# A change to a kernel

A Trainium2 kernel in raw Bass. Each change is traced through the code before it is run; then its result is given, and at the end why.

## The inputs

From the reference program:

~~~python
D_MODEL = 2048
BATCH = 1
SEQ = 256
DEPTH = 1
HEAD_DIM = 64
ATTN_WIDTH = D_MODEL // 2
N_Q_HEADS = ATTN_WIDTH // HEAD_DIM
N_KV_HEADS = N_Q_HEADS // 4
GQA_GROUP = N_Q_HEADS // N_KV_HEADS
N_BRANCH = 3
CMP_LEN = 32
CMP_STRIDE = 16
CMP_OVERLAP = CMP_LEN // CMP_STRIDE
SLC_LEN = 64
SLC_TOPK = 16
WINDOW = 512
Q_BLOCK = 64
CONV_CHANNELS = D_MODEL - ATTN_WIDTH
CONV_TAPS = 31
D_MIX = ATTN_WIDTH + CONV_CHANNELS
D_FF = ((8 * D_MODEL // 3 + 255) // 256) * 256
FFN_CONV_TAPS = 3
N_BUCKETS = 32
MAX_DISTANCE = 128
NORM_EPS = 1e-6
NEG_INF = -1e30
Q_COLS = ATTN_WIDTH
KV_COLS = N_BRANCH * 2 * N_KV_HEADS * HEAD_DIM
GATE_COLS = N_BRANCH * N_Q_HEADS
CONV_IN_COLS = 2 * CONV_CHANNELS
IN_COLS = Q_COLS + KV_COLS + GATE_COLS + CONV_IN_COLS
CHUNK = 64
Q_BLOCK_2 = 128
EPS = 1e-6
NEG_INF_2 = -1e30
MLA_HEADS = 16
MLA_Q_RANK = 768
MLA_KV_RANK = 512
MLA_NOPE = 128
MLA_ROPE = 64
MLA_V = 128
MLA_QK = MLA_NOPE + MLA_ROPE
ROPE_THETA = 10000.0
DIFF_HEADS = 8
def setup_inputs(seed=0):
    out = dict(first_inputs(seed))
    for name, value in second_inputs(seed + 1).items():
        if name != "x":
            out[name + "_2"] = value
    return out
def setup_inputs(seed=0):
    import zlib
    import numpy as np
    out = dict(_drawn_inputs(seed))
    spreads = {}
    factors = {'mix_norm_g': 3.949,
     'conv_b': 4.287,
     'conv_ln_g': 4.081,
     'conv_ln_b': 8.0,
     'ffn_norm_g': 3.248,
     'ffn_conv_b': 6.289,
     'attn_norm_g_2': 3.416,
     'b_gate_2': 21.687,
     'q_norm_g_2': 8.0,
     'kv_norm_g_2': 8.0,
     'lambda_k2_2': 4.734,
     'diff_norm_g_2': 24.047,
     'ffn_norm_g_2': 11.922,
     'final_norm_g_2': 21.855}
    for name, (base, spread) in spreads.items():
        noise = np.random.default_rng([zlib.crc32(name.encode()), seed]).standard_normal(out[name].shape)
        drawn = base * np.exp(spread * noise) if base else spread * noise
        out[name] = __import__('jax').numpy.asarray(drawn.astype(out[name].dtype))
    for name, factor in factors.items():
        out[name] = (out[name] * factor).astype(out[name].dtype)
    return out
~~~

## The kernel

This version passes the check below. Parts that the changes do not touch are left out, as marked.

~~~python
import math
from contextlib import ExitStack
import numpy as np
import concourse.bass as bass
from concourse import mybir
T = 256
D = 2048
P = 128
KT = D // P
QB = T // P
HD = 64
NQ, NKV = 16, 4
GRP = NQ // NKV
NBR = 3
# ... lines 15 to 23 left out
NBKT, MAXD = 32, 128
DFF = 5632
FT = DFF // P
FTAPS = 3
EPS = 1e-6
NEG = -1e30
RQ, RKV = 768, 512
QT, KVT = RQ // P, RKV // P
# ... lines 32 to 35 left out
DH = 8
# ... lines 37 to 39 left out
LAM0 = 0.8 - 0.6 * math.exp(0.0)
# ... lines 41 to 45 left out
VEC = {}
# ... lines 47 to 55 left out
NVEC = _n
VT = -(-NVEC // P)
CST = {}
# ... lines 59 to 61 left out
    CST[_name] = (_n, _n + _cols)
    _n += _cols
NCST = _n
# ... lines 65 to 79 left out
VEC_LOADS = sum((VEC_END - 1) // P - r // P + 1 for r, VEC_END in zip(VEC.values(), [*list(VEC.values())[1:], NVEC]))
LINKS_A = {}
LINKS_V = dict.fromkeys(UPS, 0) | {"up1_0": 4, "down1_0": 4, "up1_1": 4, "down1_1": 4, "up1_2": 4, "mla": 6, "mla_proj": 2, "diff": 11, "diff_proj": 5, "up2_0": 4, "down2_0": 4, "up2_1": 4, "down2_1": 4, "up2_2": 4}
STAT = 6
ROOT = {0: 1, "conv": 2, 1: 3, 2: 4, 3: 5, "latent": 6, "heads": 7, 4: 7 + DH, 5: 8 + DH}
# ... lines 85 to 103 left out
    before = sum(transfers(ph, k) for k in range(j + 1) if slot_of(ph, k)[0] == s)
    return i * (16 * RAWS[ph][s]) + 16 * (RAW0[ph][s] + before)
class Chain:
    def __init__(self, eng, sem):
        self.eng, self.sem, self.at, self.k, self.i, self.per = eng, sem, 0, 0, None, 0
    def link(self, ins):
        ins.then_inc(self.sem, 1)
        self.k += 1
        self.wait()
    def wait(self):
        at = self.at + self.k
        self.eng.wait_ge(self.sem, at if self.i is None else self.i * self.per + at)
    def wait_for(self, sem, value):
        self.eng.wait_ge(sem, value)
    def enter(self, i, per):
        self.at, self.k, self.i, self.per = self.at + self.k, 0, i, per
    def leave(self, steps, name=""):
        assert self.k == self.per, f"{name}: {self.k} links in a step, {self.per} declared"
        self.at, self.k, self.i = self.at + steps * self.per, 0, None
# ... lines 123 to 159 left out
def program(nc, A, cst_d, out):
# ... lines 161 to 165 left out
    with ctx:
# ... lines 167 to 169 left out
        def sem(name):
            if name not in sems:
                sems[name] = ctx.enter_context(nc.semaphore(name))
            return sems[name]
# ... lines 174 to 179 left out
        hp = sb("hp", [P, KT, 2 * T], f32r)
# ... lines 181 to 183 left out
        cst = sb("cst", [P, NCST])
        vec = sb("vec", [P, VT * P])
# ... lines 186 to 188 left out
        small = sb("small", [P, 136])
        banks = ctx.enter_context(nc.psum_tensor("banks", [P, 8, 512], f32))
        bias_d = nc.dram_tensor("bias_by_distance", (NQ, 3 * P), f32, kind="Internal").ap()
        def c_(name, rows=P, a=0, b=None):
            lo, hi = CST[name]
            return cst[0:rows, lo + a:hi if b is None else lo + b]
        ident, ones = c_("ident"), c_("ones")
        def area(at, *shape):
            n = int(np.prod(shape))
            v = arena[:, at:at + n]
            if len(shape) == 1:
                return v
            names = "abcde"[:len(shape)]
            return v.rearrange(f"p ({' '.join(names)}) -> p {' '.join(names)}", **dict(zip(names, shape)))
# ... lines 203 to 208 stand in the diff
        def spare(at, *shape):
            n = int(np.prod(shape))
            v = hp_f[:, at:at + n]
            return v if len(shape) == 1 else v.rearrange("p (a b) -> p a b", b=shape[1])
# ... lines 213 to 216 left out
        biasT = area(z, NQ, T); z += NQ * T
        kvT = area(z, NBR, 2, 2, T); kvflat = area(z, 4 * NBR, T); z += 4 * NBR * T
        Xc = area(z, 2, 2 * CSTR, CSTR); glu = area(z, 2, 2, T); z += 4 * T
        bias_row = area(z, 3 * P); z += 3 * P
# ... lines 221 to 265 left out
        out_tok = area(Z, QB, D)
        lat_units = [("latent", i, j) for i in range(2) for j in range(8)] + [("latent_last", 0, j) for j in range(4)] \
            + [("kpe", 0, j) for j in range(2)] + [("mla", 0, j) for j in range(5)]
        lat_n, lat_var, lat_root, lat_r = (small[:, 64 + 4 * j:68 + 4 * j] for j in range(4))
        neg_rq = small[:, 80:82]
        nv = area(NV0, 3, T)
        r_row = cst[:, CST["onehot"][0]:CST["onehot"][0] + T]
# ... lines 273 to 278 stand in the diff
            return vec[:, VEC[name] + k:VEC[name] + k + n]
        def lat_g(t):
            return vcol("q_norm_g_2", t) if t < QT else vcol("kv_norm_g_2", t - QT)
        def vdyn(name, e):
            return vec[:, ds(e + VEC[name], 1)]
        def tile(t, e):
            return t[:, ds(e, 1), :].rearrange("p a b -> p (a b)")
        def pair(b):
            return banks[:, b, :].rearrange("p (a n) -> p n a", a=2)
        def rows(ap, kt0, n, cols):
            return ap[kt0 * P:(kt0 + n) * P].rearrange("(k p) n -> p k n", p=P)[:, :, cols]
# ... lines 290 to 296 stand in the diff
        unit_used = sem("unit_used")
        chunk_out = sem("chunk_out")
        steps_v, steps_a, steps_g = sem("vector_steps"), sem("scalar_steps"), sem("pool_steps")
        def unit_words(ph, j):
            if ph == "mla" and j < 2:
                return 3 * 384
            return 3 * GC if ph in ("down1_2", "down2_2") else 4 * GC
# ... lines 304 to 311 stand in the diff
                for dst, src in parts:
                    sp.dma_start(dst(s), src).then_inc(raw_ready[s], 16)
            def view(k, n, a=0, b=None):
                return lambda s, k0=0, k1=None: w_raw[:, s, 0:k * n].rearrange("p (k n) -> p k n", n=n)[:, k0:k1, a:b]
# ... lines 316 to 320 left out
            def gemm(ph, w, k0, ktiles, col0):
                ku = ktiles // 4
                with sp.Fori(0, STEPS[ph]) as i:
                    for g in range(2):
                        col = sp.snap(i * (2 * GC) + (col0 + g * GC))
                        for u in range(4):
                            halves(ph, i, 4 * g + u, w, k0 + u * ku, ku, col)
            w_in = A["w_in"][0]
            for t in range(CT):
                for u in range(4):
# ... lines 331 to 336 stand in the diff
                        for kv, w1 in enumerate((w1k, w1v)):
                            sp.dma_start(w1[lo:hi_], A["cmp_w1"][0, kv].rearrange("(l d) j -> d l j", d=HD)).then_inc(loaded["cmp"], 16)
                            sp.dma_start(pos_rows[0:CLEN, kv, half, :], A["cmp_pos"][0, kv]).then_inc(loaded["cmp"], 16)
                            sp.dma_start(w2[lo:hi_, kv, :], A["cmp_w2"][0, kv]).then_inc(loaded["cmp"], 16)
# ... lines 341 to 406 left out
            for j, (b, q, _) in enumerate(PIECES):
                sp.wait_ge(sem("out_ready_a" if j % 2 else "out_ready_v"), j // 2 + 1)
                sp.dma_start(out[0].rearrange("(b p) d -> p b d", p=P)[:, b, q * 512:(q + 1) * 512],
                             out_tok[:, b, q * 512:(q + 1) * 512]).then_inc(sem("stored"), 16)
            sp.wait_ge(sem("stored"), 16 * len(PIECES))
        @block.scalar
        def _(act):
            at = Chain(act, steps_a)
            def link(ins):
                at.link(ins)
            act.dma_start(small[0:NBKT, 0:NQ], A["rel_bias"]).then_inc(loaded["bias_rows"], 16)
            def vec_load(name, ap):
                r, n, done = VEC[name], ap.shape[0], 0
# ... lines 420 to 426 stand in the diff
            for name in VEC:
                a = A[name]
                if len(a.shape) == 3:
# ... lines 430 to 433 left out
            assert vec_load.count == VEC_LOADS, vec_load.count
            def hi(ph, i, j):
                s, r = slot_of(ph, j)
                n = unit_words(ph, j)
                act.wait_ge(raw_ready[s], arrived(ph, i, j))
                act.wait_ge(unit_used, i * UPS[ph] + (U0[ph] + j + 1 - R + LEAD))
                nc.scalar.activation(w_hi[:, s, 0:n], w_raw[:, s, 0:n], ACT.Copy).then_inc(hi_ready, 1)
# ... lines 441 to 443 left out
            def stream(ph, mid=None, post=None, split=None, pre_next=True):
                def step(i, last):
# ... lines 446 to 451 left out
                    if not last:
                        for j in range(4):
                            hi(ph, i + 1, j)
# ... lines 455 to 458 left out
                with act.Fori(0, STEPS[ph] - 1) as i:
                    per = LINKS_A.get(ph, 0)
                    at.enter(i, per)
# ... lines 462 to 478 stand in the diff
            def tiny_root(count, src, dst):
                act.wait_ge(sem("variance"), count)
                nc.scalar.activation(dst, src, ACT.Sqrt).then_inc(sem("rooted"), 1)
            def finished(ph, p):
                k = CLOSING[ph]
                act.wait_ge(chunk_out, C0[ph] + 2 * p + 2 + LEAD)
                nc.scalar.activation(sq[:, 2 * p:2 * p + 2, :], x[:, 2 * p:2 * p + 2, :], ACT.Square).then_inc(sem("squares"), 1)
                for t in range(2 * p, 2 * p + 2):
                    if k == 3:
                        nc.scalar.activation(sq_g[:, t, :], x[:, t, :], ACT.Square, scale=vcol("final_norm_g", t)).then_inc(sem("squares_g"), 1)
                    dst = nrm[:, t, :] if k == 5 else (yp if k == 4 else hp)[:, t, 0:T]
                    nc.scalar.activation(dst, x[:, t, :], ACT.Copy, scale=vcol(GAIN[k], t)).then_inc(sem("gained"), 1)
            def closing(ph):
                n, nu = UPS[ph] * STEPS[ph], UPS[ph] // 2
                for m in range(4, n + 4):
                    if m < n:
                        hi(ph, m // UPS[ph], m % UPS[ph])
                    elif ph != "down2_2":
                        hi(FIRST[ph], 0, m - n)
                    if m % nu == 4 % nu and m >= nu + 4:
                        finished(ph, (m - 4) // nu - 1)
                finished(ph, 7)
# ... lines 501 to 509 stand in the diff
            for t in range(CT):
                ph, j = ("conv", 4 * t + 4) if t + 1 < CT else ("kv", 0)
                his(ph, 0, j, j + 2)
                if t:
                    glu_sigmoid(t - 1)
                his(ph, 0, j + 2, j + 4)
            his("kv", 0, 4, 6)
            glu_sigmoid(CT - 1)
            his("kv", 0, 6, 22)
# ... lines 519 to 526 left out
            nc.scalar.activation(conv_sq, conv_y, ACT.Square).then_inc(sem("conv_squares"), 1)
# ... lines 528 to 532 left out
            def exps(h):
                act.wait_ge(sem("nsa_max"), h + 1)
                e, m, l = S[h % 3 if h > 1 else 3 + h], m_nsa[h % 3], l_nsa[h % 3]
                for j, (lo, hi_) in enumerate(NSA_SEG):
                    ins = nc.scalar.activation(e[:, lo:hi_], e[:, lo:hi_], ACT.Exp, bias=m[:, j:j + 1], scale=-1.0,
                                               accum_out=l[:, j:j + 1])
                ins.then_inc(sem("nsa_exp"), 1)
            def turned(h):
                act.wait_ge(sem("nsa_turned"), h + 1)
                late, early = NSA_BANK[h % 3], NSA_BANK[h % 3] + 1
                nc.scalar.activation(ptA[h % 2], banks[:, late, :], ACT.Copy)
                nc.scalar.activation(ptB[h % 2][:, 0:256], banks[:, early, 0:256], ACT.Copy)
                nc.scalar.activation(ptB[h % 2][0:NCMP, 256:512], banks[0:NCMP, early, 256:512], ACT.Copy).then_inc(sem("nsa_pt"), 1)
            def y_hi(n):
                act.wait_ge(sem("nsa_pv"), n + 1)
                nc.scalar.activation(yp[:, n, 0:T], banks[:, 1, 0:T], ACT.Copy).then_inc(sem("nsa_hi"), 1)
# ... lines 549 to 557 left out
            nc.scalar.activation(yp[:, CT:KT, 0:T], conv_y, ACT.Copy).then_inc(sem("conv_hi"), 1)
# ... lines 559 to 574 left out
            def ffn(blk):
                for p, (t0, n) in enumerate(PARTS):
                    up = f"up{blk}_{p}"
                    done = (blk - 1) * FT // 2 + t0 // 2
                    def gate(i):
                        act.wait_ge(sem("ffn_gate"), i + (done + 1))
# ... lines 581 to 584 left out
                    else:
                        def tap(i, n, buf, dst, ch0):
                            act.wait_ge(sem("conv_in"), i * 2 + (2 * done + n + 1))
                            for c in range(2):
                                ch = i * 2 + (ch0 + t0 + c)
                                ins = nc.scalar.activation(dst[:, c, :], buf[:, c, FTAPS - 1:], ACT.Identity,
                                                           scale=vdyn("ffn_conv_w", ch + (FTAPS - 1) * 2 * FT),
                                                           bias=vdyn("ffn_conv_b", ch))
                            ins.then_inc(sem("conv_first"), 1)
                        def conv_step(i, last):
# ... lines 595 to 604 left out
                            act.wait_ge(sem("mid_ready"), i + (done + 1))
                            nc.scalar.activation(yp[:, ds(i * 2, 2), 0:T], ca, ACT.Copy).then_inc(sem("mid_hi"), 1)
# ... lines 607 to 619 left out
            def lat_pair(p):
                act.wait_ge(sem("latent_out"), p + 1)
                nc.scalar.activation(latsq[:, 2 * p:2 * p + 2, :], lat[:, 2 * p:2 * p + 2, :], ACT.Square).then_inc(sem("latent_squares"), 1)
# ... lines 623 to 629 left out
            act.wait_ge(sem("variance"), ROOT["latent"])
            nc.scalar.activation(lat_root, lat_var, ACT.Sqrt).then_inc(sem("rooted"), 1)
            act.wait_ge(sem("lambda_sums"), 1)
            nc.scalar.activation(small[:, 4:6], small[:, 2:4], ACT.Exp).then_inc(sem("lambda_exp"), 1)
            hi(*lat_units[26])
            def gate_sigmoid(ph, i, k0, dst):
                act.wait_ge(sem("gate_scaled"), i + (1 if ph == "mla" else 1 + STEPS["mla"]))
                for c in range(2):
                    nc.scalar.activation(tile(dst, i * 2 + c), gt[:, c, :], ACT.Sigmoid,
                                         bias=vdyn("b_gate_2", i * 2 + (k0 + c)))
            def soft2(name, scale, i):
                for a in range(2):
                    act.wait_ge(sem(name + "_max"), 2 * i + (a + 1))
                    for b in range(QB):
                        lo, hi_ = (0, P) if b == 0 else (P, 3 * P)
                        ins = nc.scalar.activation(S2[:, a, lo:hi_], S2[:, a, lo:hi_], ACT.Exp,
                                                   bias=small[:, 16 + 2 * a + b:17 + 2 * a + b],
                                                   scale=neg_rq[:, b:b + 1] if scale is None else scale,
                                                   accum_out=small[:, 24 + 2 * a + b:25 + 2 * a + b])
# ... lines 649 to 663 left out
            def diff(i, last):
# ... lines 665 to 670 left out
                nc.scalar.activation(o_sq, o_sb, ACT.Square).then_inc(sem("o_squares"), 1)
# ... lines 672 to 677 left out
                nc.scalar.activation(yp[:, ds(i * 2, 2), 0:T], o_sb, ACT.Copy).then_inc(sem("diff_hi"), 1)
# ... lines 679 to 686 left out
            tiny_root(ROOT[4], tiny(0), tiny(1))
            ffn(2)
            tiny_root(ROOT[5], tiny(0), tiny(1))
            act.wait_ge(sem("out_root"), 1)
            for j, (b, q, bank) in enumerate(PIECES):
                if j % 2:
                    act.wait_ge(sem("out_turned"), j + 1)
                    nc.scalar.activation(out_tok[:, b, q * 512:(q + 1) * 512], banks[:, bank, :], ACT.Copy, scale=tiny(2)[:, b:b + 1])\
                        .then_inc(sem("out_ready_a"), 1)
        @block.gpsimd
# ... lines 697 to 708 stand in the diff
                    nc.gpsimd.tensor_tensor(w_lo[:, s, 0:n], w_raw[:, s, 0:n], w_hi[:, s, 0:n].bitcast(f32), ALU.subtract)\
                        .then_inc(lo_ready[s], 1)
        @block.vector
        def _(dve):
            v = nc.vector
            at = Chain(dve, steps_v)
            link = at.link
# ... lines 716 to 721 left out
            def lows(ph, i, j0, j1):
                for j in range(j0, j1):
                    lo(ph, i, j)
# ... lines 725 to 728 left out
            def take(dst, b, rows=P):
                v.tensor_reduce(dst, pair(b)[0:rows], X, ALU.add).then_inc(chunk_out, 1)
# ... lines 731 to 782 left out
            def tiny_refine(count, var, root, dst):
                dve.wait_ge(sem("rooted"), count)
                link(v.reciprocal(dst, root))
                link(v.tensor_tensor(root, dst, dst, ALU.mult))
                link(v.scalar_tensor_tensor(root, root, -0.5, var, ALU.mult, ALU.mult))
                return v.scalar_tensor_tensor(dst, root, 1.5, dst, ALU.add, ALU.mult)
            def inverse_root(k):
                dve.wait_ge(sem("sums"), NTH[k] + 1)
                v.tensor_scalar(tiny(0), banks[:, STAT, 0:2], 1.0 / D, EPS, ALU.mult, ALU.add).then_inc(sem("variance"), 1)
                return tiny_refine(ROOT[2 if k == 3 else k], tiny(0), tiny(1), tiny(2))
            def spread(k, ph):
                link(inverse_root(k))
                r = [tiny(2)]
                if k == 3:
                    link(v.tensor_tensor(tiny(3), tiny(2), tiny(2), ALU.mult))
                    link(v.tensor_tensor(tiny(3), banks[:, STAT, 2:4], tiny(3), ALU.mult))
                    v.tensor_scalar(tiny(4), tiny(3), 1.0 / D, EPS, ALU.mult, ALU.add).then_inc(sem("variance"), 1)
# ... lines 800 to 811 left out
            def scaled(dst, count):
                at.wait_for(chunk_out, count)
                return v.tensor_tensor(dst, dst, bcast(r_row, 2), ALU.mult)
            def root_of(src, n, count, nv=nv):
                v.tensor_scalar(nv[:, 0, :], src, 1.0 / n, EPS, ALU.mult, ALU.add).then_inc(sem("variance"), 1)
                refine(count, nv)
            def refine(count, nv=nv):
                dve.wait_ge(sem("rooted"), count)
                link(v.reciprocal(nv[:, 2, :], nv[:, 1, :]))
# ... lines 821 to 861 stand in the diff
                    for c in range(2):
                        take(tile(dst, i * 4 + (c0 + c)), c0 + c)
                return run
# ... lines 865 to 877 left out
            def flipped(k):
                dve.wait_ge(sem("bias_flipped"), k + 1)
                v.tensor_scalar(biasT[:, 2 * k:2 * k + 2, :], banks[:, 4 + k % 2, :].rearrange("p (a n) -> p a n", a=2),
                                HD ** 0.5, None, ALU.mult)\
                    .then_inc(sem("bias_ready"), 1)
            def blocks(kv):
                src = kvT[:, 0, kv].rearrange("p a (n r) -> p (a n) r", r=CSTR)
                for o in range(2):
                    ins = v.tensor_tensor(Xc[:, o], src, posT[:, kv, o * CSTR:(o + 1) * CSTR].unsqueeze(1)
                                          .to_broadcast([P, 2 * CSTR, CSTR]), ALU.add)
                ins.then_inc(sem("blocks"), 1)
            def v_tokens(br):
                dve.wait_ge(sem("v_turned"), br + 1)
                v.tensor_copy(vtm[:, br], banks[:, 4, :].rearrange("p (k a n) -> p k a n", k=QB, a=2)).then_inc(sem("v_tok"), 1)
            for t in range(CT):
                if t >= 2:
                    taps(10 * t - 20, 10 * t - 15)
# ... lines 895 to 903 stand in the diff
                taps(60 + 10 * g, 65 + 10 * g)
                if g == 3:
                    dve.wait_ge(sem("hidden_mm"), 1)
# ... lines 907 to 934 left out
            v.memset(small[:, 6:7], 0.0).then_inc(sem("conv_done"), 1)
# ... lines 936 to 957 left out
            for g in range(4):
# ... lines 959 to 964 left out
                if g == 0:
                    v_tokens(1)
                    dve.wait_ge(sem("gates_turned"), 1)
                    v.tensor_copy(gtok, banks[:, 6, 64:64 + QB * NBR * NQ].rearrange("p (b n) -> p b n", b=QB)).then_inc(sem("gates_tok"), 1)
                    dve.wait_ge(sem("conv_sum"), 1)
                    link(v.tensor_scalar(nv_conv[:, 0, :], banks[:, 7, 0:T], 1.0 / CCH, None, ALU.mult))
                    v.tensor_tensor(conv_y, conv_y, bcast(nv_conv[:, 0, :], CT), ALU.subtract).then_inc(sem("conv_centred"), 1)
                    at.wait_for(sem("conv_centred"), 1)
                if g == 1:
                    dve.wait_ge(sem("gates_sigmoid"), 1)
                    g0 = gtok[:, 0, :].rearrange("p (h r) -> p h r", r=NBR)[:, :, 0]
                    link(v.tensor_scalar(g0, g0, c_("sees"), None, ALU.mult))
                    dve.wait_ge(sem("conv_sum"), 2)
                    v.tensor_scalar(nv_conv[:, 0, :], banks[:, 7, T:], 1.0 / CCH, EPS, ALU.mult, ALU.add).then_inc(sem("variance"), 1)
# ... lines 979 to 989 left out
                if g == 3:
                    lows("w_out_conv", 0, 0, 1)
                    dve.wait_ge(sem("conv_hi"), 1)
                    v.tensor_tensor(yp[:, CT:KT, T:], conv_y, yp[:, CT:KT, 0:T].bitcast(f32), ALU.subtract).then_inc(sem("mixed"), 1)
# ... lines 994 to 997 left out
            def conv_out(n):
                used("w_out_conv", 0, n + 1)
                v.tensor_tensor(x[:, n, :], banks[:, 0, n % 2 * T:(n % 2 + 1) * T], x[:, n, :], ALU.add).then_inc(chunk_out, 1)
# ... lines 1001 to 1024 left out
            def residual(c0):
                def run(i):
                    for c in range(c0, c0 + 2):
                        xt = tile(x, i * 4 + c)
                        link(v.tensor_tensor(xt, banks[:, c, 0:T], xt, ALU.add))
                        v.tensor_tensor(xt, banks[:, c, T:], xt, ALU.add).then_inc(chunk_out, 1)
# ... lines 1031 to 1033 left out
            def ffn(blk):
# ... lines 1035 to 1037 left out
                for p, (t0, n) in enumerate(PARTS):
                    up, down = f"up{blk}_{p}", f"down{blk}_{p}"
                    done = (blk - 1) * FT // 2 + t0 // 2
# ... lines 1041 to 1044 left out
                    def conv(i, n, buf, dst, ch0):
                        at_ch = [i * 2 + (ch0 + t0 + c) for c in range(2)]
                        dve.wait_ge(sem("conv_first"), i * 2 + (2 * done + n + 1))
# ... lines 1048 to 1055 left out
                    def conv_step(i, last):
# ... lines 1057 to 1065 left out
                        conv(i, 1, ug, cg, FT).then_inc(sem("ffn_gate"), 1)
                        if not last:
                            lows(up, nxt, 4, 5)
                        dve.wait_ge(sem("ffn_sigmoid"), i + (done + 1))
# ... lines 1070 to 1074 left out
                        dve.wait_ge(sem("mid_hi"), i + (done + 1))
                        v.tensor_tensor(mid[:, :, T:], ca, mid[:, :, 0:T].bitcast(f32), ALU.subtract).then_inc(sem("mid"), 1)
# ... lines 1077 to 1084 left out
                    def work(i):
                        dve.wait_ge(sem("ffn_sigmoid"), i + (done + 1))
# ... lines 1087 to 1090 left out
                        v.tensor_tensor(mid[:, :, T:], ca, mid[:, :, 0:T].bitcast(f32), ALU.subtract).then_inc(sem("mid"), 1)
                        at.wait_for(sem("mid"), i + (done + 1))
# ... lines 1093 to 1123 left out
                        v.scalar_tensor_tensor(x[:, t, :], x[:, t, :], vcol("final_norm_g", t), r_x, ALU.mult, ALU.mult)
# ... lines 1125 to 1134 left out
            v.tensor_scalar(lat_var, lat_var, EPS, None, ALU.add).then_inc(sem("variance"), 1)
# ... lines 1136 to 1162 left out
            def mla(i, last):
# ... lines 1164 to 1215 left out
                v.tensor_tensor(y[:, :, T:], banks[:, 5, :].rearrange("p (a n) -> p a n", a=2), y[:, :, 0:T].bitcast(f32),
                                ALU.subtract).then_inc(sem("mla_lo"), 1)
            loop("mla", mla)
            def project(ph, c0):
                def run(i):
                    for c in range(c0, c0 + 2):
                        take(tmp[:, c, :], c)
                    at.wait_for(chunk_out, i * 4 + (C0[ph] + c0 + 2 + LEAD))
# ... lines 1224 to 1233 left out
            def diff(i, last):
# ... lines 1235 to 1278 left out
                v.tensor_scalar(nv[:, 0, :], banks[:, 5, 0:T], 1.0 / (2 * P), EPS, ALU.mult, ALU.add).then_inc(sem("variance"), 1)
# ... lines 1280 to 1283 left out
                    ins = v.scalar_tensor_tensor(o_sb[:, c, :], o_sb[:, c, :], vcol("diff_norm_g_2", c), nv[:, 2, :], ALU.mult, ALU.mult)
# ... lines 1285 to 1289 left out
                v.tensor_tensor(y[:, :, T:], o_sb, y[:, :, 0:T].bitcast(f32), ALU.subtract).then_inc(sem("diff_mixed"), 1)
# ... lines 1291 to 1294 left out
            def split_merged(i):
                m, h = merged[:, ds(i * 4, 4), :], hp[:, ds(i * 4, 4), :]
                link(v.tensor_copy(h[:, :, 0:T], m))
                v.tensor_tensor(h[:, :, T:], m, h[:, :, 0:T].bitcast(f32), ALU.subtract).then_inc(sem("merged_lo"), 1)
# ... lines 1299 to 1310 left out
        def _(pe):
            mm = nc.tensor.matmul
            def turn(dst, src, rows=P):
                return nc.tensor.transpose(dst, src, ident[0:rows, 0:rows])
# ... lines 1315 to 1323 left out
            def unit(ph, i, j, k0, ku, cols, where, rhs, kt_last, operand=None, kt_first=0):
# ... lines 1325 to 1328 left out
                for k in range(ku):
                    kt = k0 + k
                    for c, b in enumerate(where):
                        at = k * cols + c * P
# ... lines 1333 to 1379 left out
            def spread(k):
                pe.wait_ge(sem("diagonal"), NTH[k] + 1)
                if k == 3:
                    mm(banks[:, 5, T:], ones, nv[:, 1, :], start=True, stop=True)
                mm(banks[:, 5, 0:T], ones, nv[:, 0, :], start=True, stop=True).then_inc(sem("spread"), 1)
            def opening(k, at):
                return {(0, 1): lambda: stats(k, KT - 4, KT), at: lambda: spread(k)}
            def sums(dst, src, n):
# ... lines 1388 to 1432 stand in the diff
                    o, r = divmod(l, CSTR)
                    for a in range(2):
                        h = slice(a * HD, (a + 1) * HD)
                        blk = Xc[h, o].rearrange("p (a n) r -> p a n r", a=2)[:, :, o:o + NCMP, r]
                        ins = mm(banks[h, 6, 32 * kv:32 * kv + 2 * NCMP].rearrange("p (a n) -> p a n", a=2), w1[h, l, :], blk,
                                 start=l == 0, stop=l == CLEN - 1, skip_group_check=True)
                ins.then_inc(sem("hidden_mm"), 1)
            def v_turn(br):
                for k in range(QB):
# ... lines 1442 to 1444 left out
            for g in range(6):
# ... lines 1446 to 1448 left out
                if g == 1:
                    pe.wait_ge(loaded["cmp"], 16 * 12)
                    pe.wait_ge(sem("bias_ready"), 8)
# ... lines 1452 to 1473 left out
            def scores(n):
# ... lines 1475 to 1486 left out
                for r, b in heads:
                    mm(banks[:, b + 1, 272:272 + NCMP0], qT[r, n, 0:P], kc[r, 0:NCMP0], start=True, stop=True).then_inc(sem("nsa_scores"), 1)
            for g in range(4):
# ... lines 1490 to 1503 left out
                if g == 2:
# ... lines 1505 to 1507 left out
                    pe.wait_ge(sem("variance"), ROOT["conv"])
                    scores(0)
            def turns(h):
# ... lines 1511 to 1517 left out
                turn(banks[0:NCMP, s + 1, 384:512], e[:, 768:768 + NCMP]).then_inc(sem("nsa_turned"), 1)
# ... lines 1519 to 1550 left out
            pe.wait_ge(sem("nsa_lo"), NQ // 2)
            gemm("w_out", yp, CT, lambda u: None)
            def ffn(blk, k):
                h, m = (hp, yp) if blk == 1 else (yp, hp)
                for p, (t0, n) in enumerate(PARTS):
                    gemm(f"up{blk}_{p}", h, KT, normed(k), opening(k, (0, 3)) if p == 0 else {})
                    done = (blk - 1) * FT // 2 + t0 // 2
                    gemm(f"down{blk}_{p}", m, n, lambda u: (sem("mid"), done + -(-(u + 1) * (n // 4) // 2)))
# ... lines 1559 to 1563 left out
            mm(banks[:, 6, T:T + 2], ones, small[:, 8:10], start=True, stop=True).then_inc(sem("lambda_mm"), 1)
# ... lines 1565 to 1567 left out
            def latent_sums():
                mm(banks[:, 4, 0:4], ident, zeros, start=True, stop=False, skip_group_check=True)
                for t in range(QT + KVT):
                    pe.wait_ge(sem("latent_squares"), t // 2 + 1)
                    at = 0 if t < QT else 2
# ... lines 1573 to 1587 left out
            def mla(i, last):
# ... lines 1589 to 1594 left out
                mm(banks[:, 6, 0:T], c_("rot"), qraw, start=True, stop=True).then_inc(sem("mla_rot"), 1)
# ... lines 1596 to 1686 left out
            pe.wait_ge(sem("variance"), ROOT[5])
# ... lines 1688 to 1693 left out
def kernel(**inputs):
# ... lines 1695 to 1705 left out
    cst = nc.dram_tensor("tables", (P, NCST), _mybir.dt.float32, kind="ExternalInput").ap()
# ... lines 1707 to 1710 left out
~~~

## The check

Each version is built for the chip and then run in the instruction-level simulator with its race detector on. The run must end, and the outputs must be finite and agree with the reference within bounds. A version can fail by a data race, a semaphore race, a deadlock, NaN or inf, wrong values, a read of memory that it has not written, or a refusal by the build. The simulator fills memory that was never written with NaN and refuses most reads of bytes that still belong to an earlier tile.

## Change 1, to the kernel above

~~~diff
--- before.py
+++ after.py
@@ -203,6 +203,7 @@
         W0, W1, Z, NV0 = 0, KT * T, 2 * KT * T, 15700 - 3 * T
         x_tok = area(W0, QB, D)
         vec_rows = area(Z, VT, P)
+        x_squares = area(W1, QB, D)
         nrm = area(W0, KT, T)
         sq = area(W1, KT, T)
         sq_g = area(W0, KT, T)
@@ -273,6 +274,8 @@
         r_x = nv[:, 2, :]
         r_kv = nv[:, 1, :]
         zeros = small[:, 48:52]
+        x_sums, x_var, x_root, x_r, gain0 = (small[:, a:b] for a, b in ((64, 66), (66, 68), (68, 70), (70, 72), (72, 88)))
+        XN_BANK = (4, 5, 6, 7, 2, 3, 4, 5)
         def tiny(j):
             return small[:, 32 + 2 * j:34 + 2 * j]
         def vcol(name, k=0, n=1):
@@ -290,7 +293,7 @@
         bias_win = yp_f[:, 0:NQ * T].rearrange("p (h n) -> p h n", n=T)
         w1k, w1v = (yp_f[:, (NQ + 8 * kv) * T:(NQ + 8 * kv + 8) * T].rearrange("p (l n) -> p l n", n=HD) for kv in range(2))
         block = ctx.enter_context(nc.Block())
-        loaded = {n: sem("loaded_" + n) for n in ("x", "cst", "vec", "cmp", "bias_rows", "bias")}
+        loaded = {n: sem("loaded_" + n) for n in ("ident", "x0", "x1", "cst", "g0", "vec", "cmp", "bias_rows", "bias")}
         raw_ready = [sem(f"raw_ready{s}") for s in range(R)]
         lo_ready = [sem(f"lo_ready{s}") for s in range(R)]
         hi_ready = sem("hi_ready")
@@ -304,8 +307,11 @@
         FIRST = {n: m for (n, *_), (m, *_) in zip(PHASES, PHASES[1:])}
         @block.sync
         def _(sp):
-            sp.dma_start(x_tok, A["x"][0].rearrange("(b p) d -> p b d", p=P)).then_inc(loaded["x"], 16)
-            sp.dma_start(cst[:], cst_d).then_inc(loaded["cst"], 16)
+            i0, i1 = CST["ident"]
+            assert i0 == 0
+            sp.dma_start(cst[:, i0:i1], cst_d[:, i0:i1]).then_inc(loaded["ident"], 16)
+            for b in range(QB):
+                sp.dma_start(x_tok[:, b, :], A["x"][0, b * P:(b + 1) * P, :]).then_inc(loaded[f"x{b}"], 16)
             def unit(ph, i, j, parts):
                 s, r = slot_of(ph, j)
                 sp.wait_ge(lo_ready[s], i * (UPS[ph] // R) + (r + 1))
@@ -331,6 +337,8 @@
                     unit("conv", 0, 4 * t + u, [(lambda s, h=h: w_raw[:, s, 0:4 * GC].rearrange(
                         "p (k n) -> p k n", n=GC)[:, :, h * P:(h + 1) * P],
                         rows(w_in, 4 * u, 4, ds(CONV0 + h * CCH + t * P, P))) for h in range(2)])
+                    if t == 0 and u == 1:
+                        sp.dma_start(cst[:, i1:], cst_d[:, i1:]).then_inc(loaded["cst"], 16)
                 if t == 0:
                     for half in range(2):
                         lo, hi_ = half * HD, (half + 1) * HD
@@ -420,7 +428,7 @@
                 while done < n:
                     p, t = (r + done) % P, (r + done) // P
                     m = min(n - done, P - p)
-                    act.dma_start(vec_rows[p:p + m, t, :], ap[done:done + m, :]).then_inc(loaded["vec"], 16)
+                    act.dma_start(vec_rows[p:p + m, t, :], ap[done:done + m, :]).then_inc(loaded["g0" if name == "mix_norm_g" else "vec"], 16)
                     vec_load.count += 1
                     done += m
             vec_load.count = 0
@@ -462,17 +470,6 @@
                     step(i, False)
                 at.leave(STEPS[ph] - 1, ph)
                 step(STEPS[ph] - 1, True)
-            def x_squares(name, per):
-                for b in range(KT // 2):
-                    act.wait_ge(sem(name), b // per + 1)
-                    nc.scalar.activation(sq[:, 2 * b:2 * b + 2, :], x[:, 2 * b:2 * b + 2, :], ACT.Square).then_inc(sem("squares"), 1)
-            def norm(between):
-                root(ROOT[0])
-                between()
-                for b in range(4):
-                    act.wait_ge(sem("normed"), b + 1)
-                    nc.scalar.activation(hp[:, 4 * b:4 * b + 4, 0:T], nrm[:, 4 * b:4 * b + 4, :], ACT.Copy)\
-                        .then_inc(sem("normed_hi"), 1)
             def root(count, nv=nv):
                 act.wait_ge(sem("variance"), count)
                 nc.scalar.activation(nv[:, 1, :], nv[:, 0, :], ACT.Sqrt).then_inc(sem("rooted"), 1)
@@ -501,9 +498,21 @@
             def his(ph, i, j0, j1):
                 for j in range(j0, j1):
                     hi(ph, i, j)
-            x_squares("x_transposed", 1)
-            his("conv", 0, 0, 3)
-            norm(lambda: hi("conv", 0, 3))
+            for b in range(QB):
+                act.wait_ge(loaded[f"x{b}"], 16)
+                ins = nc.scalar.activation(x_squares[:, b, :], x_tok[:, b, :], ACT.Square, accum_out=x_sums[:, b:b + 1])
+            ins.then_inc(sem("squares"), KT // 2)
+            hi("conv", 0, 0)
+            tiny_root(ROOT[0], x_var, x_root)
+            hi("conv", 0, 1)
+            act.wait_ge(sem("gain"), 1)
+            for q in range(KT // 2):
+                if q in (2, 4):
+                    hi("conv", 0, 1 + q // 2)
+                act.wait_ge(sem("x_scaled"), q + 1)
+                for t in range(2 * q, 2 * q + 2):
+                    ins = nc.scalar.activation(hp[:, t, 0:T], banks[:, XN_BANK[q], t % 2 * T:(t % 2 + 1) * T], ACT.Copy, scale=gain0[:, t:t + 1])
+                ins.then_inc(sem("normed_hi"), 1)
             def glu_sigmoid(t):
                 act.wait_ge(chunk_out, C0["conv"] + 2 * t + 2 + LEAD)
                 nc.scalar.activation(banks[:, 6, 0:T], glu[:, t % 2, 1, :], ACT.Sigmoid).then_inc(sem("glu_sigmoid"), 1)
@@ -697,12 +706,14 @@
         def _(pool):
             for s in range(R):
                 nc.gpsimd.memset(small[:, 60 + s:61 + s], 0.0).then_inc(lo_ready[s], 1)
-            pool.wait_ge(sem("bias_row"), 1)
-            pool.dma_start(bias_d, bias_row[0:NQ, :]).then_inc(sem("bias_stored"), 16)
-            pool.wait_ge(sem("bias_stored"), 16)
-            pool.dma_start(bias_win, bass.AP(bias_d.tensor, 0, [[1, P], [3 * P, NQ], [1, T]])).then_inc(loaded["bias"], 16)
             for ph in ("conv", "kv", "gates", "q"):
                 for j in range(3 if ph == "conv" else 0, UPS[ph]):
+                    if ph == "conv" and j == 7:
+                        pool.wait_ge(sem("bias_row"), 1)
+                        pool.dma_start(bias_d, bias_row[0:NQ, :]).then_inc(sem("bias_stored"), 16)
+                    if ph == "conv" and j == 10:
+                        pool.wait_ge(sem("bias_stored"), 16)
+                        pool.dma_start(bias_win, bass.AP(bias_d.tensor, 0, [[1, P], [3 * P, NQ], [1, T]])).then_inc(loaded["bias"], 16)
                     s = slot_of(ph, j)[0]
                     n = unit_words(ph, j)
                     pool.wait_ge(hi_ready, U0[ph] + j + 1)
@@ -821,41 +832,41 @@
                 link(v.tensor_tensor(nv[:, 1, :], nv[:, 2, :], nv[:, 2, :], ALU.mult))
                 link(v.scalar_tensor_tensor(nv[:, 1, :], nv[:, 1, :], -0.5, nv[:, 0, :], ALU.mult, ALU.mult))
                 link(v.scalar_tensor_tensor(nv[:, 2, :], nv[:, 1, :], 1.5, nv[:, 2, :], ALU.add, ALU.mult))
-            def norm():
-                dve.wait_ge(sem("sum_of_squares"), 1)
-                root_of(banks[:, 4, 0:T], D, ROOT[0])
-                def scale(b):
-                    for t in range(4 * b, 4 * b + 4):
-                        ins = v.scalar_tensor_tensor(nrm[:, t, :], x[:, t, :], vcol("mix_norm_g", t), nv[:, 2, :], ALU.mult, ALU.mult)
-                    ins.then_inc(sem("normed"), 1)
-                def low(b):
-                    dve.wait_ge(sem("normed_hi"), b + 1)
-                    v.tensor_tensor(hp[:, 4 * b:4 * b + 4, T:], nrm[:, 4 * b:4 * b + 4, :],
-                                    hp[:, 4 * b:4 * b + 4, 0:T].bitcast(f32), ALU.subtract).then_inc(sem("normed_lo"), 1)
-                for b in range(4):
-                    scale(b)
-                    if b:
-                        low(b - 1)
-                low(3)
             v.memset(zeros, 0.0)
             v.memset(small[:, 59:60], 0.0).then_inc(chunk_out, LEAD)
+            def turned(k):
+                dve.wait_ge(sem("x_turned"), k + 1)
+                v.tensor_copy(x[:, 2 * k:2 * k + 2, :], banks[:, k, :].rearrange("p (a n) -> p a n", a=2))\
+                    .then_inc(sem("x_transposed"), 1)
+            def normed(q0, q1):
+                for q in range(q0, q1):
+                    dve.wait_ge(sem("normed_hi"), q + 1)
+                    for t in range(2 * q, 2 * q + 2):
+                        ins = v.scalar_tensor_tensor(hp[:, t, T:], banks[:, XN_BANK[q], t % 2 * T:(t % 2 + 1) * T], gain0[:, t:t + 1],
+                                                     hp[:, t, 0:T].bitcast(f32), ALU.mult, ALU.subtract)
+                    ins.then_inc(sem("normed_lo"), 1)
+            for k in range(6):
+                turned(k)
+            dve.wait_ge(sem("squares"), KT // 2)
+            v.tensor_scalar(x_var, x_sums, 1.0 / D, EPS, ALU.mult, ALU.add).then_inc(sem("variance"), 1)
+            turned(6)
+            turned(7)
+            link(tiny_refine(ROOT[0], x_var, x_root, x_r))
+            for b in range(QB):
+                ins = v.tensor_scalar(nv[:, 0, b * P:(b + 1) * P], ident, x_r[:, b:b + 1], None, ALU.mult)
+            ins.then_inc(sem("x_diagonal"), 1)
+            dve.wait_ge(sem("gain_turned"), 1)
+            v.tensor_copy(gain0, banks[:, 0, 0:KT]).then_inc(sem("gain"), 1)
+            at.wait_for(sem("gain"), 1)
+            lows("conv", 0, 0, 1)
+            normed(0, 2)
+            lows("conv", 0, 1, 2)
+            normed(2, 4)
+            lows("conv", 0, 2, 3)
+            normed(4, KT // 2)
             dve.wait_ge(sem("bias_mm"), 1)
             v.memset(bias_row[0:NQ, T:], NEG)
             v.tensor_copy(bias_row[0:NQ, 0:T], banks[0:NQ, 7, 0:T]).then_inc(sem("bias_row"), 1)
-            for k in range(8):
-                dve.wait_ge(sem("x_turned"), k + 1)
-                v.tensor_copy(x[:, 2 * k:2 * k + 2, :], banks[:, k, :].rearrange("p (a n) -> p a n", a=2))\
-                    .then_inc(sem("x_transposed"), 1)
-            dve.wait_ge(sem("vec_turned"), 1)
-            v.tensor_copy(vec[:, 0:512], banks[:, 0, :])
-            link(v.tensor_copy(vec[:, 512:VT * P], banks[:, 1, 0:VT * P - 512]))
-            link(v.tensor_tensor(vcol("attn_norm_g_2", 0, KT), vcol("attn_norm_g_2", 0, KT), vcol("final_norm_g", 0, KT), ALU.mult))
-            v.tensor_scalar(vcol("diff_norm_g_2", 0, 2), vcol("diff_norm_g_2", 0, 2), 1.0 - LAM0, None, ALU.mult)
-            v.tensor_tensor(small[:, 8:9], vcol("lambda_q1_2"), vcol("lambda_k1_2"), ALU.mult)
-            link(v.tensor_tensor(small[:, 9:10], vcol("lambda_q2_2"), vcol("lambda_k2_2"), ALU.mult))
-            lows("conv", 0, 0, 3)
-            norm()
-            dve.wait_ge(sem("normed_lo"), 4)
             link(v.memset(u[:, :, 0:32], 0.0))
             def to(dst, c0):
                 def run(i):
@@ -895,9 +906,20 @@
                 used("conv", 0, 4 * t + 4)
                 take(glu[:, t % 2, 0, :], t % 2 * 2)
                 take(glu[:, t % 2, 1, :], t % 2 * 2 + 1)
+                if t == 0:
+                    dve.wait_ge(sem("vec_turned"), 1)
+                    v.tensor_copy(vec[:, 0:512], banks[:, 4, :])
+                    v.tensor_copy(vec[:, 512:VT * P], banks[:, 5, 0:VT * P - 512]).then_inc(sem("vec_copied"), 1)
+                    at.wait_for(sem("vec_copied"), 1)
+                    link(v.tensor_tensor(vcol("attn_norm_g_2", 0, KT), vcol("attn_norm_g_2", 0, KT), vcol("final_norm_g", 0, KT), ALU.mult))
+                    v.tensor_scalar(vcol("diff_norm_g_2", 0, 2), vcol("diff_norm_g_2", 0, 2), 1.0 - LAM0, None, ALU.mult)
+                    v.tensor_tensor(small[:, 8:9], vcol("lambda_q1_2"), vcol("lambda_k1_2"), ALU.mult)
+                    link(v.tensor_tensor(small[:, 9:10], vcol("lambda_q2_2"), vcol("lambda_k2_2"), ALU.mult))
                 if t >= 2:
                     taps(10 * t - 15, 10 * t - 10)
-                flipped(t)
+                if t >= 4:
+                    flipped(2 * t - 8)
+                    flipped(2 * t - 7)
                 dve.wait_ge(sem("glu_sigmoid"), t + 1)
                 link(v.tensor_tensor(u[:, t, 32:], glu[:, t % 2, 0, :], banks[:, 6, 0:T], ALU.mult))
             for g in range(6):
@@ -1388,45 +1410,57 @@
                 for t in range(n):
                     ins = mm(dst, ones, src[:, t, :], start=t == 0, stop=t == n - 1)
                 return ins
-            def norm():
-                for t in range(KT):
-                    if t % 2 == 0:
-                        pe.wait_ge(sem("squares"), t // 2 + 1)
-                    ins = mm(banks[:, 4, 0:T], ones, sq[:, t, :], start=t == 0, stop=t == KT - 1)
-                ins.then_inc(sem("sum_of_squares"), 1)
-            pe.wait_ge(loaded["cst"], 16)
-            pe.wait_ge(loaded["bias_rows"], 16)
-            mm(banks[0:NQ, 7, 0:T], small[0:NBKT, 0:NQ], c_("onehot", NBKT, 0, T), start=True, stop=True).then_inc(sem("bias_mm"), 1)
-            pe.wait_ge(loaded["x"], 16)
-            for k in range(8):
-                if k == 7:
-                    pe.wait_ge(sem("bias_row"), 1)
-                for t in range(2):
-                    for b in range(QB):
+            pe.wait_ge(loaded["ident"], 16)
+            for b in range(QB):
+                pe.wait_ge(loaded[f"x{b}"], 16)
+                for k in range(8):
+                    for t in range(2):
                         ins = turn(banks[:, k, t * T + b * P:t * T + (b + 1) * P], x_tok[:, b, (2 * k + t) * P:(2 * k + t + 1) * P])
-                ins.then_inc(sem("x_turned"), 1)
-            pe.wait_ge(loaded["vec"], 16 * VEC_LOADS)
-            pe.wait_ge(sem("x_transposed"), 2)
-            for t in range(VT):
-                ins = turn(banks[:, t // 4, (t % 4) * P:(t % 4 + 1) * P], vec_rows[:, t, :])
-                if t == 3:
+                    if b:
+                        ins.then_inc(sem("x_turned"), 1)
+                if b == 0:
                     ins.then_inc(unit_used, LEAD)
-            ins.then_inc(sem("vec_turned"), 1)
-            pe.wait_ge(sem("x_transposed"), 8)
-            norm()
+            pe.wait_ge(loaded["g0"], 16)
+            pe.wait_ge(sem("x_transposed"), 1)
+            turn(banks[:, 0, 0:KT], vec_rows[0:KT, 0, :], KT).then_inc(sem("gain_turned"), 1)
+            pe.wait_ge(sem("x_diagonal"), 1)
+            def x_scaled(q0, q1):
+                for q in range(q0, q1):
+                    pe.wait_ge(sem("x_transposed"), min(XN_BANK[q] + 1 if q < 4 else 8, 8))
+                    if q >= 6:
+                        pe.wait_ge(sem("normed_lo"), q - 5)
+                    for t in range(2 * q, 2 * q + 2):
+                        for b in range(QB):
+                            ins = mm(banks[:, XN_BANK[q], t % 2 * T + b * P:t % 2 * T + (b + 1) * P], x_tok[:, b, t * P:(t + 1) * P],
+                                     nv[:, 0, b * P:(b + 1) * P], start=True, stop=True)
+                    ins.then_inc(sem("x_scaled"), 1)
+            x_scaled(0, 6)
             def normed(k):
                 if k == 0:
-                    return lambda u: (sem("normed_lo"), u + 1)
+                    return lambda u: (sem("normed_lo"), 2 * u + 2)
                 return lambda u: (sem("gained_lo"), KT * NTH[k] + 4 * u + 4)
             for t in range(CT):
                 free("conv", 0, 2 * t - 2)
                 for u in range(4):
                     unit("conv", 0, 4 * t + u, 4 * u, 4, GC, (t % 2 * 2, t % 2 * 2 + 1), hp, KT - 1, normed(0)(u) if t == 0 else None)
+                    if t == 0 and u == 0:
+                        x_scaled(6, 8)
+                    if t == 0 and u == 1:
+                        pe.wait_ge(loaded["cst"], 16)
+                        pe.wait_ge(loaded["bias_rows"], 16)
+                        mm(banks[0:NQ, 7, 0:T], small[0:NBKT, 0:NQ], c_("onehot", NBKT, 0, T), start=True, stop=True).then_inc(sem("bias_mm"), 1)
                 if t == 0:
+                    pe.wait_ge(loaded["vec"], 16 * (VEC_LOADS - 1))
+                    for k in range(VT):
+                        ins = turn(banks[:, 4 + k // 4, (k % 4) * P:(k % 4 + 1) * P], vec_rows[:, k, :])
+                    ins.then_inc(sem("vec_turned"), 1)
+                if t == 4:
                     pe.wait_ge(loaded["bias"], 16)
-                if t >= 2:
-                    pe.wait_ge(sem("bias_ready"), t - 1)
-                mm(banks[:, 4 + t % 2, :], c_("flip"), bias_win[:, 2 * t:2 * t + 2, :], start=True, stop=True).then_inc(sem("bias_flipped"), 1)
+                    pe.wait_ge(sem("vec_copied"), 1)
+                for k in range(2 * t - 8, 2 * t - 6) if t >= 4 else ():
+                    if k >= 2:
+                        pe.wait_ge(sem("bias_ready"), k - 1)
+                    mm(banks[:, 4 + k % 2, :], c_("flip"), bias_win[:, 2 * k:2 * k + 2, :], start=True, stop=True).then_inc(sem("bias_flipped"), 1)
             def hidden(kv, w1):
                 pe.wait_ge(sem("blocks"), kv + 1)
                 for l in range(CLEN):
~~~

### Trace

1. The diff, in order.
- Arena and small: `x_squares = area(W1, QB, D)`; `x_sums` to `gain0` take `small` 64:88; `XN_BANK = (4, 5, 6, 7, 2, 3, 4, 5)`.
- Semaphores: `loaded` gains ident, x0, x1 and g0, and loses x.
- Sync: ident columns first, x in two halves, the rest of `cst` after conv unit 1.
- Scalar: the `mix_norm_g` load counts on g0; squares use `accum_out`, with one +8 on `squares`; `hp` high halves come from PSUM.
- Pool: the bias store moves to conv j = 7, the bias reload to j = 10.
- Vector: norm rewritten, `vec` copy moved into t = 0, flips moved to t >= 4.
- Tensor: transposes run b outermost, then gain turn, diagonal matmuls into `XN_BANK`, bias matmul after unit 1, vec turns after t = 0, flips two per t.

2. Arena extents. D is 2048 and KT*T is 4096, so `x_tok` is words 0..4096 and `x_squares` is 4096..8192, the same words as `sq`. `vec_rows` starts at 8192. The squares themselves are never read; only `x_sums` is. Later `sq` writes come from Scalar after its wait for `variance`, which Vector raises only after waiting for `squares`.

3. `small`. Pool's memsets use 60+s for s < R. The high-half prefetches cover four slots, which fits R = 4 and columns 60..63, below 64; R's own line is left out. `lat_n` onward share 64..82, but in the latent phase. rel_bias sits in columns 0..16, and `small[:, 8:9]` is written at t = 0 only after `vec_turned`, which PE issues after the bias matmul. Vector also waited `bias_mm`, so that overwrite is ordered.

4. Transposes. For b = 0 PE writes all 8 banks without an increment, and the last carries `unit_used` += LEAD. For b = 1 each k increments `x_turned`, giving 1..8. Vector's `turned(k)` waits k+1 and copies bank k while PE writes later banks. `first_mm` clears bits, not data, as the Trainium skill's PSUM page says, so the b = 0 half survives. Both halves are present when read.

5. Sum of squares. Scalar waits x0 and x1, writes `x_sums[:, 0:1]` and `[:, 1:2]`, and the second adds 8 to `squares`. Vector waits for 8, which equals KT // 2, the total the removed block gave, so later `squares` counts keep their base. Vector writes `x_var` and raises `variance` to 1; `tiny_root(1, x_var, x_root)` raises `rooted` to 1; `tiny_refine` waits 1. Its reads of `x_var` are ordered through Scalar. The result is linked before the diagonals read it.

6. Diagonal. `ident` is read on Vector without its own wait. Does anything order it? PE waited `loaded["ident"]` before the transposes, and Vector waited `x_turned`, so yes. Output `nv[:, 0, :]` is 256 wide. The product is out[d, tok] = x[tok, d] * r[tok], with K = 128 tokens, which is the intended scaled transpose.

7. Gain. `turn(banks[:, 0, 0:KT], vec_rows[0:KT, 0, :], KT)` waits g0 = 16 and `x_transposed` 1, so bank 0 has been copied. It needs `mix_norm_g` at row 0 in one DMA; the `VEC` order is left out. A single load is consistent with `VEC_LOADS - 1` in the later wait. Vector copies `gain0`, raises `gain`, and waits on it itself; Scalar waits too.

8. Banks in `x_scaled`. q = 0..3 wait `x_transposed` 5, 6, 7, 8 for banks 4..7; q = 4, 5 wait 8 for banks 2, 3. q = 6 reuses bank 4 and waits `normed_lo` 1; q = 7 reuses bank 5 and waits 2. Could Scalar and Vector read one bank together? Vector's pair q waits `normed_hi` q+1, raised after Scalar's second read of that pair, and Scalar then moves to the next bank. No overlap. `normed_lo` implies both readers finished, so each rewrite is safe.

9. Operands. Vector's `scalar_tensor_tensor` has one PSUM tensor (`banks`) and one SBUF tensor (`hp`), within the skill's one-PSUM-input limit. The low half is x*r*g minus the rounded high half. Scalar's Copy with a per-partition scale matches `finished`.

10. Deadlock at the start. PE unit 0 waits `normed_lo` 2 and the slot-0 low; Vector gives `lows` 0, then `normed(0, 2)`. Scalar does hi 0, hi 1, then q = 0, 1, hi 2, q = 2, 3, hi 3, q = 4, 5, and q = 6 waits `x_scaled` 7. PE issues `x_scaled(6, 8)` after unit 0, needing only `normed_lo` 1 and 2. Vector's `lows` 1 needs hi 1 and `lows` 2 needs hi 2, both earlier on Scalar. Unit 1 waits 4, unit 2 waits 6, unit 3 waits 8. No cycle.

11. Bias path. The bias matmul writes bank 7 after unit 1 waited `normed_lo` 4, so q = 3 is consumed. The rest of `cst` was issued by Sync after unit 1's load, with no dependence on PE. Vector makes `bias_row` after `normed(4, 8)`. Pool holds at j = 7 for it, having already served j = 3 for unit 3, and nothing before `bias_row` needs j = 7. PE waits `loaded["bias"]` at t = 4, which needs only Pool's j = 10. No circle.

12. Conv bank reuse. t = 0 writes banks 0, 1 after `x_transposed` 8 and the gain copy. t = 1 writes 2, 3 after unit 3's `normed_lo` 8, so q = 4, 5 are consumed. Vec turns write banks 4, 5 after that same 8. Flips at t = 4 wait `vec_copied`.

13. Flips. t = 4..7 give k = 0..7 in pairs on both engines; k >= 2 waits `bias_ready` k-1, meaning the earlier user of bank 4 + k % 2 was copied. At t = 5, k = 3 waits 2, supplied by Vector's t = 4 trip. The total is 8, matching the wait at g = 1.

14. Longer lives. `x_tok` is read until `x_scaled` 8; `bias_row` and the `u` memset follow `normed(4, 8)`, so they are ordered. `vec_rows` is now read after conv t = 0, while `bias_row`, `u` headers and `glu` for t = 0 are written earlier on Vector. Does any of them lie in 8192 onward? `bias_row` was already written alongside a live `vec_rows`, so it must be clear of it. `glu` is directly below `bias_row`, 1024 words lower; the start of z and the place of `u` are left out. Nothing printed puts either over `vec_rows`. `biasT` writes begin at t = 4, after `vec_turned`.

15. Readers of `vec` come after the t = 0 copy: `taps` start at t = 2. The dependent multiplies follow the `vec_copied` wait, and `nv` is next reused long after `x_scaled`.

16. Forecast. The printed waits close every bank, count and queue order. The riskiest new access is the late read of `vec_rows`, whose neighbours' addresses are partly unseen; for x itself, the closing line is `pe.wait_ge(sem("normed_lo"), q - 5)`. A pass is expected, with residual risk of a race on left-out arena lines.

Verdict before the run: it passes the check (chance of passing: 80 in 100).

### Result

The version passed the check. It also gave the right result on a Trainium2 chip.

## Why change 1 passed

A near version failed with a semaphore race:

~~~text
SemaphoreRace: PE (I-9495) waits for semaphore $101 loaded_x >= 16, which can be met by SP (I-53) (incremented it to 16) and also by SP (I-54) (incremented it to 32): on hardware the wait may pass after either.
~~~

From that version to this one:

~~~diff
--- before.py
+++ after.py
@@ -294,5 +294,5 @@
         w1k, w1v = (yp_f[:, (NQ + 8 * kv) * T:(NQ + 8 * kv + 8) * T].rearrange("p (l n) -> p l n", n=HD) for kv in range(2))
         block = ctx.enter_context(nc.Block())
-        loaded = {n: sem("loaded_" + n) for n in ("ident", "x", "cst", "g0", "vec", "cmp", "bias_rows", "bias")}
+        loaded = {n: sem("loaded_" + n) for n in ("ident", "x0", "x1", "cst", "g0", "vec", "cmp", "bias_rows", "bias")}
         raw_ready = [sem(f"raw_ready{s}") for s in range(R)]
         lo_ready = [sem(f"lo_ready{s}") for s in range(R)]
@@ -312,5 +312,5 @@
             sp.dma_start(cst[:, i0:i1], cst_d[:, i0:i1]).then_inc(loaded["ident"], 16)
             for b in range(QB):
-                sp.dma_start(x_tok[:, b, :], A["x"][0, b * P:(b + 1) * P, :]).then_inc(loaded["x"], 16)
+                sp.dma_start(x_tok[:, b, :], A["x"][0, b * P:(b + 1) * P, :]).then_inc(loaded[f"x{b}"], 16)
             def unit(ph, i, j, parts):
                 s, r = slot_of(ph, j)
@@ -500,5 +500,5 @@
                     hi(ph, i, j)
             for b in range(QB):
-                act.wait_ge(loaded["x"], 16 * (b + 1))
+                act.wait_ge(loaded[f"x{b}"], 16)
                 ins = nc.scalar.activation(x_squares[:, b, :], x_tok[:, b, :], ACT.Square, accum_out=x_sums[:, b:b + 1])
             ins.then_inc(sem("squares"), KT // 2)
@@ -1413,5 +1413,5 @@
             pe.wait_ge(loaded["ident"], 16)
             for b in range(QB):
-                pe.wait_ge(loaded["x"], 16 * (b + 1))
+                pe.wait_ge(loaded[f"x{b}"], 16)
                 for k in range(8):
                     for t in range(2):
~~~

The easiest place to break is the arrival of `x_tok`. The passing kernel loaded it with one DMA on `loaded["x"]`. The change issues two, one per block of 128 tokens, and both PE and Scalar start on block 0 while block 1 may still be in flight.

The version holds because each block has its own semaphore. Sync's `.then_inc(loaded[f"x{b}"], 16)` pairs with `pe.wait_ge(loaded[f"x{b}"], 16)` and `act.wait_ge(loaded[f"x{b}"], 16)`, so a full 16 can come from one DMA only.

The near version put both DMAs on `loaded["x"]` and waited for `16 * (b + 1)`. Its message names PE's wait for 16 as one that I-53 (to 16) or I-54 (to 32) can meet. The differing lines are exactly the semaphore list, the increment and the two waits.

The deciding rule stands in the message. The Trainium skill's DMA page gives the reason: a DMA's engines finish independently, so with two DMAs in flight on one semaphore, early increments of the second can fill the first's count. The first transposes could then read part of block 0 stale; that was not run on a chip.

A total wait stays safe: `loaded["vec"]` is waited for at `16 * (VEC_LOADS - 1)`, all of its loads.

The trace in hindsight. No step decided it. Step 5 says only "Scalar waits x0 and x1", and step 4 starts from the transposes; whether two DMAs could meet one wait was not asked, though step 1 recorded the split.

Step 16 is false: "for x itself, the closing line is `pe.wait_ge(sem("normed_lo"), q - 5)`". That line, with values 1 and 2, guards the reuse of PSUM banks 4 and 5 for q = 6 and 7. The arrival of x is closed by `loaded[f"x{b}"]`.

Steps 3 (R = 4), 7 (row 0 of `VEC`) and 14 (arena addresses) rested on left-out lines; the pass does not fix their values.

To carry over. When one load is split into several DMAs whose parts are consumed as they arrive, check that each wait for a part has a semaphore that no other DMA increments, unless that increment is ordered after the wait or after the increments that the wait counts; a shared semaphore also serves a wait for the full total.
